# A change to a kernel

A Trainium2 kernel in Tile. Each change is traced through the code before it is run; then its result is given, and at the end why.

## The inputs

From the reference program:

~~~python
D_MODEL = 1024
BATCH = 1
SEQ = 512
DEPTH = 1
GDN_HEADS = 8
GDN_DK = 128
GDN_DV = 128
GDN_CONV = 4
GDN_CHUNK = 64
DIL_PATTERN = ((128, 1), (512, 4), (2048, 16))
DIL_HEADS_PER_GROUP = 4
DIL_HD = 128
DIL_BLOCK = 128
N_EXPERTS = 64
TOP_K = 8
N_GROUPS = 8
TOPK_GROUPS = 4
D_EXPERT = 256
D_SHARED = 256
ROUTE_SCALE = 2.5
MOE_TOKEN_BLOCK = 512
EPS = 1e-6
GDN_QK_W = GDN_HEADS * GDN_DK
GDN_V_W = GDN_HEADS * GDN_DV
N_DIL_GROUPS = len(DIL_PATTERN)
DIL_HEADS = N_DIL_GROUPS * DIL_HEADS_PER_GROUP
DIL_W = DIL_HEADS * DIL_HD
DIL_OUT_W = DIL_HEADS_PER_GROUP * DIL_HD
SPLIT_WIDTHS = (GDN_QK_W, GDN_QK_W, GDN_V_W, GDN_V_W, GDN_HEADS, GDN_HEADS,
                DIL_W, DIL_W, DIL_W, D_MODEL, D_MODEL)
IN_W = sum(SPLIT_WIDTHS)
SPLIT_OFFSETS = tuple(sum(SPLIT_WIDTHS[:i + 1]) for i in range(len(SPLIT_WIDTHS) - 1))
kernel_name = "hybrid_gdn_dilated_moe_adaln"
_drawn_inputs = setup_inputs
def setup_inputs(seed: int = 0) -> dict:
    key = jax.random.key(seed)
    ks = jax.random.split(key, 24)
    L, D, E = DEPTH, D_MODEL, N_EXPERTS
    nrm = lambda k, shape, scale: jax.random.normal(k, shape, jnp.float32) * scale
    dt = jnp.exp(jax.random.uniform(ks[7], (L, GDN_HEADS), jnp.float32, math.log(1e-3), math.log(1e-1)))
    return {
        "x": nrm(ks[0], (BATCH, SEQ, D), 1.0),
        "c": nrm(ks[1], (BATCH, D), 1.0),
        "w_ada": nrm(ks[2], (L, D, 6 * D), 0.5 * D ** -0.5),
        "b_ada": nrm(ks[3], (L, 6 * D), 0.02),
        "g_mix": 1.0 + nrm(ks[4], (L, D), 0.05),
        "w_in": nrm(ks[5], (L, D, IN_W), D ** -0.5),
        "gdn_conv_w": nrm(ks[6], (L, GDN_CONV, 2 * GDN_QK_W + GDN_V_W), 0.5),
        "gdn_a_log": jnp.log(jax.random.uniform(ks[8], (L, GDN_HEADS), jnp.float32, 1.0, 16.0)),
        "gdn_dt_bias": dt + jnp.log(-jnp.expm1(-dt)),
        "gdn_norm_g": 1.0 + nrm(ks[9], (L, GDN_DV), 0.05),
        "dil_q_norm_g": 1.0 + nrm(ks[10], (L, DIL_HD), 0.05),
        "dil_k_norm_g": 1.0 + nrm(ks[11], (L, DIL_HD), 0.05),
        "w_up_gdn": nrm(ks[12], (L, GDN_V_W, D), GDN_V_W ** -0.5),
        "w_up_dil": nrm(ks[13], (L, DIL_OUT_W, D), DIL_OUT_W ** -0.5),
        "w_out": nrm(ks[14], (L, D, D), D ** -0.5),
        "g_ffn": 1.0 + nrm(ks[15], (L, D), 0.05),
        "w_router": nrm(ks[16], (L, D, E), D ** -0.5),
        "router_bias": nrm(ks[17], (L, E), 0.01),
        "w_exp_gate": nrm(ks[18], (L, E, D, D_EXPERT), D ** -0.5),
        "w_exp_up": nrm(ks[19], (L, E, D, D_EXPERT), D ** -0.5),
        "w_exp_down": nrm(ks[20], (L, E, D_EXPERT, D), D_EXPERT ** -0.5),
        "w_sh_gate": nrm(ks[21], (L, D, D_SHARED), D ** -0.5),
        "w_sh_up": nrm(ks[22], (L, D, D_SHARED), D ** -0.5),
        "w_sh_down": nrm(ks[23], (L, D_SHARED, D), D_SHARED ** -0.5),
    }
def setup_inputs(seed=0):
    import zlib
    import numpy as np
    out = dict(_drawn_inputs(seed))
    spreads = {}
    factors = {'gdn_norm_g': 3.615, 'dil_q_norm_g': 8.0, 'dil_k_norm_g': 7.662}
    for name, (base, spread) in spreads.items():
        noise = np.random.default_rng([zlib.crc32(name.encode()), seed]).standard_normal(out[name].shape)
        drawn = base * np.exp(spread * noise) if base else spread * noise
        out[name] = __import__('jax').numpy.asarray(drawn.astype(out[name].dtype))
    for name, factor in factors.items():
        out[name] = (out[name] * factor).astype(out[name].dtype)
    return out
~~~

## The kernel

This version passes the check below. Parts that the changes do not touch are left out, as marked.

~~~python
from contextlib import ExitStack
import concourse.bass as bass
import concourse.tile as tile
from concourse import mybir
from concourse._compat import with_exitstack
from concourse.masks import make_identity
F32 = mybir.dt.float32
F32R = mybir.dt.float32r
BF16 = mybir.dt.bfloat16
I32 = mybir.dt.int32
AF = mybir.ActivationFunctionType
ALU = mybir.AluOpType
# ... lines 13 to 15 left out
P = 128
T = 512
D = 1024
KD = D // P
M = 64
NT = T // P
EPS = 1e-6
H = 8
# ... lines 24 to 30 stand in the diff
NJ = 31
TRIPLES = (5, 11, 17)
BIG = 1e30
BACK = (10, 12, 13, 16, 18, 19, 22, 24)
HALVES = ((0, 4), (4, 8))
THIRDS = ((0, 3), (3, 6), (6, 8))
QUARTERS = ((0, 2), (2, 4), (4, 6), (6, 8))
ORDER = "Q0 V0 Z0 Z1 Q1 x0 i0 V14 c0 V24 c1 Q24 Z2 c2 V3 Q3 Z3 c3".split()
C_K, C_Q, C_V, C_Z, C_BA = 1024, 0, 2048, 3072, 4096
C_DQ, C_DK, C_DV, C_GA, C_GB = 4112, 5648, 7184, 8720, 9744
class Fixed:
    def __init__(self, tiles):
        self.tiles = tiles
        self.turn = {tag: 0 for tag in tiles}
    def tile(self, shape, dt, name=None, tag=None, bufs=None):
        ts = self.tiles[tag]
        self.turn[tag] += 1
        return ts[(self.turn[tag] - 1) % len(ts)]
def take(pool, specs):
    tiles = {}
    for tag, (shape, dt, bufs) in specs.items():
        tiles[tag] = []
        for _ in range(bufs):
            t = pool.tile(shape, dt, name="fx", tag=tag, bufs=bufs)
            tiles[tag].append(t)
    return Fixed(tiles)
class Builder:
    def __init__(self, ctx, tc, A, out, dbg=None, stop=None):
        self.ctx, self.tc, self.nc = ctx, tc, tc.nc
        self.A, self.out, self.dbg, self.stop = A, out, dbg or {}, stop
        self.const = ctx.enter_context(tc.tile_pool(name="const", bufs=1))
        self.ring = ctx.enter_context(tc.tile_pool(name="ring", bufs=2))
        self.dram = ctx.enter_context(tc.tile_pool(name="scratch", bufs=1, space=DRAM))
        self.psum = ctx.enter_context(tc.tile_pool(name="psum", bufs=2, space=PSUM))
# ... lines 65 to 93 left out
        self.waiting = [[n - 1, g] for n, g in self.waiting if n > 1]
# ... lines 95 to 102 left out
    def raw4(self):
        t = self.ring.tile([P, 1024], F32, name="raw4", tag="raw4", bufs=4)
        return t
    def split8(self, src, kd, n, pool_half=False):
        nc = self.nc
        hi = self.ring.tile([P, 2048], F32R, name="hi8", tag="hi8", bufs=2)
        lo = self.ring.tile([P, 2048], F32R, name="lo8", tag="lo8", bufs=2)
        half = kd * n // 2
        for j in range(2):
# ... lines 112 to 114 left out
            nc.scalar.copy(hi[:, s], raw)
            eng = nc.gpsimd if pool_half and j else nc.vector
            eng.tensor_sub(lo[:, s], raw, hi[:, s].bitcast(F32))
        hv = hi[:, : kd * n].rearrange("p (k n) -> p k n", n=n)
        lv = lo[:, : kd * n].rearrange("p (k n) -> p k n", n=n)
        return hv, lv
    def w_in_block(self, c0, pool_half=False):
        src = self.A["w_in"][0].rearrange("(k p) f -> p k f", p=P)[:, :, c0 : c0 + 256]
        return self.split8(src, KD, 256, pool_half)
    def mm3(self, out, ls, rs, kd, part=None):
        for k in part or range(kd):
            last = self.mm3_step(out, [ls(s, k) for s in range(2)], [rs(s, k) for s in range(2)], k, kd)
        return last
    def mm3_step(self, out, l, r, k, kd):
# ... lines 129 to 131 left out
        return nc.tensor.matmul(out, l[1], r[0], start=False, stop=(k == kd - 1)).ins
    def transpose(self, out, in_):
        n = in_.shape[0]
        return self.nc.tensor.transpose(out=out, in_=in_, identity=self.ident[:n, :n]).ins
    def sqrt(self, out, in_):
        self.nc.gpsimd.tensor_tensor(out, in_, self.pw[:, 1:2].to_broadcast(list(in_.shape)), op=ALU.pow)
    def rsqrt(self, out, in_):
        return self.nc.gpsimd.tensor_tensor(out, in_, self.pw[:, 0:1].to_broadcast(list(in_.shape)), op=ALU.pow).ins
    def constants(self):
# ... lines 141 to 151 left out
        A = self.A
        self.vr = c.tile([P, P], F32, name="vr")
        nc.vector.memset(self.vr, 0.0)
        nc.scalar.dma_start(self.vr[0:48, :], A["b_ada"][0].rearrange("(t f) -> t f", f=P))
        nc.scalar.dma_start(self.vr[48:56, :], A["g_mix"][0].rearrange("(t f) -> t f", f=P))
        cc = c.tile([P, KD], F32, name="cc")
        nc.scalar.dma_start(cc, A["c"][0].rearrange("(p k) -> p k", k=KD))
# ... lines 159 to 163 left out
    def vectors(self):
        nc, c = self.nc, self.const
        ps = self.ps_tp()
        self.transpose(ps[:, 0:P], self.vr)
        self.vt = c.tile([P, P], F32, name="vt")
        return nc.vector.tensor_copy(self.vt, ps[:, 0:P]).ins
    def more_vectors(self):
        nc, c, A = self.nc, self.const, self.A
        cvr = c.tile([96 + 3, P], F32, name="cvr")
        nc.sync.dma_start(cvr[0:96], A["gdn_conv_w"][0].rearrange("j (t c) -> (j t) c", c=P))
        for x, name in enumerate(("gdn_norm_g", "dil_q_norm_g", "dil_k_norm_g")):
            nc.sync.dma_start(cvr[96 + x : 97 + x], A[name])
        ps = self.ps_tp()
# ... lines 177 to 185 left out
    def ada_load(self, c0):
        src = self.A["w_ada"][0].rearrange("(p k) f -> p k f", k=KD)
# ... lines 188 to 193 left out
    def ada_block(self, c0):
        nc = self.nc
        w = self.ada_load(c0)
        acc = self.ring.tile([P, 256], F32, name="acc", tag="acc", bufs=2)
        nc.vector.tensor_scalar_mul(acc, w(0), self.cs[:, 0:1])
        for k in range(1, KD):
            nc.vector.scalar_tensor_tensor(acc, w(k), self.cs[:, k : k + 1], acc, op0=ALU.mult, op1=ALU.add)
        return acc
    def ada_columns(self, pool, idx, b, ps):
        nc = self.nc
        w = self.ada_load(idx * D + b * 256)
        cs = lambda k: self.cs[:, k : k + 1]
        acc = self.ring.tile([P, 256], F32, name="acc", tag="acc", bufs=2)
        prod = pool.tile([P, 4, 256], F32, name="prod", tag="uu", bufs=2)
        nc.vector.tensor_scalar_mul(acc, w(0), cs(0))
        for k in range(1, 4):
            dve = nc.vector.scalar_tensor_tensor(acc, w(k), cs(k), acc, op0=ALU.mult, op1=ALU.add)
# ... lines 211 to 214 left out
        accs = acc, prod[:, 0]
        for j in range(2):
            for x, acc in enumerate(accs):
                pe = nc.tensor.matmul(ps[:, j : j + 1], acc[:, j * P : (j + 1) * P], self.ones[:, 0:1], start=(x == 0),
                                      stop=(x == 1))
        return dve.ins, pe.ins
    def ada_rows(self, b):
        nc = self.nc
        idx, bb = 2 + b // 4, b % 4
        acc = self.ada_block(idx * D + bb * 256)
        def done():
            ps = self.ps_mm()
            for j in range(2):
                t = idx * 8 + 2 * bb + j
                o = ps[0:1, j * P : (j + 1) * P]
                nc.tensor.matmul(o, self.ones[:, 0:1], acc[:, j * P : (j + 1) * P], start=True, stop=False)
                nc.tensor.matmul(o, self.ident[:, t : t + 1], self.vr, start=False, stop=True)
            row = self.ring.tile([1, 256], F32, name="row", tag="row", bufs=2)
            nc.scalar.copy(row, ps[0:1, 0:256])
            nc.sync.dma_start(self.modd[idx - 2 : idx - 1, bb * 256 : (bb + 1) * 256], row)
        return done
    def input_stage(self, pool):
        nc, A = self.nc, self.A
# ... lines 238 to 240 left out
        for i in range(NT):
            xt = self.opool.tile([P, D], F32, name="xt", tag="o4", bufs=4)
            nc.sync.dma_start(xt, A["x"][0, i * P : (i + 1) * P, :])
            sq = pool.tile([P, D], F32, name="sq", tag="kdec", bufs=4)
            ss = pool.tile([P, 1], F32, name="ss", tag="ss1", bufs=2)
            nc.scalar.activation(sq, xt, AF.Square, scale=float(D) ** -0.5, accum_out=ss)
# ... lines 247 to 323 left out
        self.pe, self.waiting, self.chain, self.free = [pe], [], iter(()), True
    def gate_weights(self, pool):
        nc, A = self.nc, self.A
# ... lines 327 to 333 left out
    def gdn_gates(self, pool):
        nc, A = self.nc, self.A
        ps = self.early[2]
# ... lines 337 to 339 left out
    def gdn_rates(self, pool, baT):
        nc, A = self.nc, self.A
# ... lines 342 to 526 left out
        ps = self.ps_tp()
# ... lines 528 to 534 left out
    def gdn_solve(self, pool):
# ... lines 536 to 548 left out
        self.tb = self.dram.tile([P, 32, 32], F32, name="tb")
# ... lines 550 to 564 left out
    def gdn_inverse(self, pool, dq0, pair):
# ... lines 566 to 577 left out
        def second(hh):
            us = slice(hh * NT, hh * NT + NT)
            p2, p3 = bank(), bank()
# ... lines 581 to 657 left out
        for hh, h in heads:
# ... lines 659 to 682 left out
        for hh in range(HALF):
            ov = vn[:, hh * NT : (hh + 1) * NT, :]
            nc.vector.tensor_mul(ov, ov, self.zs[pair][:, :, hh * P : (hh + 1) * P])
    def gdn(self, dq0):
        nc, tc = self.nc, self.tc
        with tc.tile_pool(name="gdn", bufs=1, side="right", reuse_waits="tile") as pool:
# ... lines 689 to 798 left out
    def dil_attend(self, pool, g, pr, qT, kT, vv):
# ... lines 800 to 803 left out
        def scores(i2):
            sc = pool.tile([P, 512], F32, name="sc", tag="sc", bufs=2)
            ps = self.ps_sm()
            if g:
                xs = slice(i2 * 4, i2 * 4 + 4)
                s3 = sc.rearrange("p (x t) -> p x t", t=P)
                p3 = ps.rearrange("p (x t) -> p x t", t=P)
# ... lines 811 to 816 left out
            else:
                xs = slice(i2 * 2, i2 * 2 + 2)
                lo = P if i2 == 0 else 0
                s3 = sc.rearrange("p (x t) -> p x t", t=256)[:, :, lo:256]
                p3 = ps.rearrange("p (x t) -> p x t", t=256)[:, :, lo:256]
# ... lines 822 to 847 left out
        def values(i2):
# ... lines 849 to 857 left out
            return last.ins
# ... lines 859 to 914 left out
    def dil_exchange(self, pool, pr, gs):
# ... lines 916 to 918 left out
        for g in gs:
            sd = self.dram.tile([T, 2, 2], F32, name="sd%d%d" % (g, pr))
            src, dst = (inorder, strided) if g == 0 else (strided, inorder)
            nc.sync.dma_start(src(sd), self.st[g][pr].rearrange("p (i h) x -> p i h x", h=2))
            o = pool.tile([P, 8, 2], F32, name="so%d%d" % (g, pr))
            nc.sync.dma_start(o.rearrange("p (i h) x -> p i h x", h=2), dst(sd))
            self.so[g][pr] = o
    def dil_mix(self, pool, pr):
# ... lines 927 to 942 left out
        hi = self.opool.tile([P, 2, T], F32R, name="ybh", tag="o4", bufs=4)
        lo = self.opool.tile([P, 2, T], F32R, name="ybl", tag="o4", bufs=4)
        for hh in range(2):
# ... lines 946 to 949 left out
            nc.scalar.copy(yb.rearrange("p (l r) -> p l r", r=4), pb.rearrange("p (r l) -> p l r", r=4))
# ... lines 951 to 954 left out
            nc.scalar.copy(hi[:, hh, :], yb)
            nc.vector.tensor_sub(lo[:, hh, :], yb, hi[:, hh, :].bitcast(F32))
        self.ybT.append((hi, lo))
# ... lines 958 to 968 left out
    def dilated(self, ypool, dq0):
        nc, tc = self.nc, self.tc
        qkv = self.first
        with tc.tile_pool(name="dil", bufs=1, side="right", reuse_waits="tile") as pool:
# ... lines 973 to 991 left out
    def merge(self, pool):
# ... lines 993 to 995 left out
        A = self.A
        ug = A["w_up_gdn"][0].rearrange("(k p) f -> p k f", p=P)
        ud = A["w_up_dil"][0].rearrange("(k p) f -> p k f", p=P)
        def yb(s, k):
            return self.ybT[k // 2][s][:, k % 2, :]
        for m2 in range(4):
            cs = slice(m2 * 256, m2 * 256 + 256)
            parts = [[None, None], [None, None]]
            for a in range(2):
                w = self.w_in_block((C_GA, C_GB)[a] + m2 * 256)
                gates = []
                for j in range(2):
                    ps = self.ps_mm()
                    self.mm3(ps, lambda s, k: w[s][:, k, j * P : (j + 1) * P], lambda s, k: self.hT[s][:, k, :], KD)
# ... lines 1010 to 1014 left out
                for j in range(2):
                    ps = self.ps_mm()
                    rs = (lambda s, k: self.yaT[s][:, k, :]) if a == 0 else yb
                    self.mm3(ps, lambda s, k: w[s][:, k, j * P : (j + 1) * P], rs, kd)
                    nc.vector.scalar_tensor_tensor(gates[j], gates[j], 1.0, ps, op0=ALU.add, op1=ALU.mult)
                    parts[a][j] = gates[j]
            for j in range(2):
# ... lines 1022 to 1025 left out
                hi, lo = [mT[s][m // 4][:, m % 4, :] for s in range(2)]
                nc.scalar.copy(hi, x)
                nc.vector.tensor_sub(lo, x, hi.bitcast(F32))
        self.mT = mT
    def meta_constants(self, late):
        nc, c = self.nc, self.meta
        A = self.A
        wr = self.raw4()[:, 0 : KD * E].rearrange("p (k e) -> p k e", e=E)
        nc.sync.dma_start(wr, A["w_router"][0].rearrange("(p k) e -> p k e", k=KD))
        self.wr = late.tile([P, KD, 2, E], F32R, name="wr", tag="wr", bufs=1)
        nc.scalar.copy(self.wr[:, :, 0], wr)
        nc.vector.tensor_sub(self.wr[:, :, 1], wr, self.wr[:, :, 0].bitcast(F32))
        self.rb = c.tile([P, E], F32, name="rb")
        nc.sync.dma_start(self.rb, A["router_bias"][0].partition_broadcast(P))
# ... lines 1040 to 1042 left out
        self.gt2 = self.opool.tile([P, D], F32, name="gt2", tag="o4", bufs=4)
# ... lines 1044 to 1067 left out
                              self.ipf.to_broadcast([P, NT * NQ]))
        nc.gpsimd.memset(self.rv[:, :, :, 2:3], 1.0)
        nc.gpsimd.memset(self.rv[:, :, NPAIR : NPAIR + NS, 6:9], 0.0)
        self.maskb = c.tile([P, NT, E], BF16, name="maskb")
        self.pre = c.tile([P, NT + 1, E], BF16, name="pre")
        nc.gpsimd.memset(self.pre[:, 0, :], 0.0)
        self.pre2 = c.tile([P, NT + 1, 2, NPAIR], BF16, name="pre2")
        nc.gpsimd.memset(self.pre2[:, 0], 0.0)
# ... lines 1076 to 1084 stand in the diff
        nc.vector.tensor_scalar(self.ranks[:, 1, 0:NPAIR], self.iota[0:E, 0:NPAIR], -1.0, float(2 * NPAIR - 1),
                                op0=ALU.mult, op1=ALU.add)
        nc.vector.tensor_copy(self.ranks[:, :, NPAIR + NS : NQ],
                              self.iota[0:E, 0 : 2 * NO].rearrange("e (s q) -> e s q", s=2))
        self.keyr = c.tile([E, E], F32, name="keyr")
        self.keyc = c.tile([E, 1], F32, name="keyc")
        for k, v in ((self.keyr, self.iota[0:E, 0:E]), (self.keyc, self.ipf[0:E])):
            nc.vector.tensor_scalar(k, v, NS - 0.5, -1e6, op0=ALU.is_lt, op1=ALU.mult)
# ... lines 1093 to 1096 left out
        self.wexp = [A["w_exp_gate"][0].rearrange("e (p k) f -> e p (k f)", k=KD),
                     A["w_exp_up"][0].rearrange("e (p k) f -> e p (k f)", k=KD),
                     A["w_exp_down"][0].rearrange("e (p j) d -> e p (j d)", j=2)]
    def route(self, a, b):
        nc, n = self.nc, b - a
        th = self.thr[:, a:b]
        sel4 = self.ring.tile([P, NT, E], F32, name="r_sel", tag="row", bufs=2)
        g8 = self.ring.tile([P, NT, 8, 8], F32, name="r_g8", tag="row", bufs=2)
        sel = sel4[:, 0:n]
        nc.vector.scalar_tensor_tensor(sel, th, 0.5, self.rb[:, None, :].to_broadcast([P, n, E]), op0=ALU.mult,
# ... lines 1107 to 1137 left out
        nc.vector.tensor_tensor(self.comb[:, a:b], self.comb[:, a:b], sm[:, :, 0:1].to_broadcast([P, n, E]),
# ... lines 1139 to 1146 left out
    def positions(self):
        nc = self.nc
        qs = slice(NPAIR, NPAIR + NS)
        self.split3([self.rv[:, :, qs, 3 + x] for x in range(3)], self.comb[:, :, 0:NS],
                    self.sp3[:, :, 0, 0:NS])
        ps = self.ps_tp()
        o = ps[:, 0 : NT * NS].rearrange("p (i q) -> p i q", q=NS)
        nc.tensor.matmul(o, self.strict, self.maskb[:, :, 0:NS], start=True, stop=False)
        nc.tensor.matmul(o, self.onesb, self.pre[:, 0:NT, 0:NS], start=False, stop=True)
        nc.vector.scalar_tensor_tensor(self.posm[:, :, qs], o, 1.0, self.maskb[:, :, 0:NS], op0=ALU.add,
                                       op1=ALU.mult)
    def pair_experts(self):
        nc, c = self.nc, self.meta
        pc = self.ps_tp()
        nc.tensor.matmul(pc[0:E, 0:1], self.pre[:, NT, :], self.onesb[:, 0:1], start=True, stop=True)
        nc.tensor.matmul(pc[0:E, 1 : 1 + E], self.onesb[:, 0:E], self.pre[:, NT, :], start=True, stop=True)
        kc, kr = self.keyc, self.keyr
        nc.vector.scalar_tensor_tensor(kc, pc[0:E, 0:1], 64.0, kc, op0=ALU.mult, op1=ALU.add)
        nc.vector.scalar_tensor_tensor(kr, pc[0:E, 1 : 1 + E], 64.0, kr, op0=ALU.mult, op1=ALU.add)
        rank = c.tile([E, 1], F32, name="rank")
        nc.vector.scalar_tensor_tensor(kr, kr, kc, self.ones[0:E, 0:E], op0=ALU.is_gt, op1=ALU.mult, accum_out=rank)
        self.perm = c.tile([E, 2, NQ], F32, name="perm")
        nc.vector.tensor_scalar(self.perm, self.ranks, rank, None, op0=ALU.is_equal)
        pi = self.ps_tp()
        nc.tensor.matmul(pi[0:1, 0 : 2 * NQ], self.ipf[0:E], self.perm.rearrange("e s q -> e (s q)"),
# ... lines 1172 to 1174 left out
    def pair_weights(self):
        nc, c = self.nc, self.meta
        ct = self.dq0.tile([P, T], F32, name="ct", tag="qn", bufs=1)[0:E].rearrange("e (i t) -> e i t", t=P)
        pt = self.ps_tp()
        for i in range(NT):
            self.transpose(pt[0:E, i * P : (i + 1) * P], self.comb[:, i, :])
        nc.scalar.copy(ct, pt[0:E].rearrange("e (i t) -> e i t", t=P))
        n2 = 2 * NPAIR
        pw = self.ps_tp()
        for i in range(NT):
            nc.tensor.matmul(pw[:, i * n2 : (i + 1) * n2], ct[:, i, :], self.perm[:, :, 0:NPAIR], start=True, stop=True)
        w4 = pw[:, 0 : NT * n2].rearrange("p (i s q) -> p i s q", i=NT, s=2)
        nc.scalar.copy(self.wab, w4)
        mk = self.mk = c.tile([P, NT, 2, NPAIR], BF16, name="mk")
        nc.vector.tensor_single_scalar(mk, w4, 0.0, op=ALU.not_equal)
        nc.vector.tensor_tensor(mk[:, :, 0], mk[:, :, 0], mk[:, :, 1], op=ALU.is_gt)
    def pair_rows(self):
        nc, c, mk = self.nc, self.meta, self.mk
        n2 = 2 * NPAIR
        pre = self.pre2
        for i in range(NT):
            nc.vector.tensor_tensor(pre[:, i + 1], pre[:, i], mk[:, i], op=ALU.add)
        po = self.ps_tp()
        o = po[:, 0 : NT * n2]
        o4 = o.rearrange("p (i s q) -> p i s q", i=NT, s=2)
        flat = lambda x: x.rearrange("p i s q -> p (i s q)")
        nc.tensor.matmul(o, self.strict, flat(mk), start=True, stop=False)
        nc.tensor.matmul(o, self.onesb, flat(pre[:, 0:NT]), start=False, stop=True)
        cnt = po[:, NT * n2 : NT * n2 + n2]
        nc.tensor.matmul(cnt, self.onesb, pre[:, NT].rearrange("p s q -> p (s q)"), start=True, stop=True)
        u = self.sp3
        nc.vector.scalar_tensor_tensor(u, o4, 1.0, mk, op0=ALU.add, op1=ALU.mult)
        pos = self.posm[:, :, 0:NPAIR]
        cb = c.tile([P, 2, NPAIR], F32, name="cb")
        nc.vector.tensor_scalar(cb[:, 0], cnt[:, NPAIR:n2], float(M), None, op0=ALU.min)
        nc.vector.tensor_scalar(cb[:, 1], cnt[:, NPAIR:n2], -float(M), 0.0, op0=ALU.add, op1=ALU.max)
        bc = lambda x: cb[:, x : x + 1].to_broadcast([P, NT, NPAIR])
        nc.vector.tensor_tensor(pos, mk[:, :, 0], bc(0), op=ALU.mult)
        nc.vector.tensor_tensor(pos, pos, u[:, :, 0], op=ALU.add)
        t = u[:, :, 0]
        nc.vector.scalar_tensor_tensor(t, pos, P + 0.5, bc(1), op0=ALU.is_gt, op1=ALU.mult)
        nc.vector.tensor_tensor(pos, pos, t, op=ALU.add)
        nc.vector.tensor_scalar(t, u[:, :, 1], M + 0.5, float(P - M), op0=ALU.is_gt, op1=ALU.mult)
        nc.vector.tensor_tensor(pos, pos, t, op=ALU.add)
        nc.vector.tensor_tensor(pos, pos, u[:, :, 1], op=ALU.add)
        rw = self.rv[:, :, 0:NPAIR, 3:9].rearrange("p i q (s x) -> p i s q x", x=3)
        for s in range(2):
            self.split3([rw[:, :, s, :, x] for x in range(3)], self.wab[:, :, s], u[:, :, s])
    def over_rows(self):
        nc, c = self.nc, self.meta
        qs = slice(NPAIR + NS, NQ)
        ov = c.tile([P, NT, 2, NO], BF16, name="ov")
        po = self.posm[:, :, 0 : 2 * NO].rearrange("p i (s q) -> p i s q", s=2)
        mb = self.mk[:, :, 1, 0 : 2 * NO].rearrange("p i (s q) -> p i s q", s=2)
        nc.vector.tensor_single_scalar(ov, po, P + 0.5, op=ALU.is_gt)
        nc.vector.tensor_tensor(ov, ov, mb, op=ALU.is_gt)
        nc.vector.scalar_tensor_tensor(po, ov, 0.5, po, op0=ALU.is_lt, op1=ALU.mult)
        mo = self.mo = c.tile([P, NT, NO], BF16, name="mo")
        nc.vector.tensor_tensor(mo, ov[:, :, 0], ov[:, :, 1], op=ALU.max)
        for s in range(2):
            nc.vector.tensor_tensor(self.rv[:, :, qs, 3 + 3 * s : 6 + 3 * s], self.rv[:, :, s * NO : s * NO + NO, 3:6],
                                    ov[:, :, s, :, None].to_broadcast([P, NT, NO, 3]), op=ALU.mult)
        ps = self.ps_tp()
        flat = lambda x: x.rearrange("p i q -> p (i q)")
        nc.tensor.matmul(ps[:, 0 : NT * NO], self.strict, flat(mo), start=True, stop=False)
        for i in range(1, NT):
            nc.tensor.matmul(ps[:, i * NO : NT * NO], self.onesb, flat(mo[:, 0 : NT - i]), start=False,
                             stop=(i == NT - 1))
        o = ps[:, 0 : NT * NO].rearrange("p (i q) -> p i q", q=NO)
        nc.vector.scalar_tensor_tensor(self.posm[:, :, qs], o, 1.0, mo, op0=ALU.add, op1=ALU.mult)
    def split_flat(self, src, hi, lo):
        nc = self.nc
        for j in range(2):
            s = slice(j * 1024, j * 1024 + 1024)
            raw = self.raw4()
            nc.sync.dma_start(raw, src[:, s])
            nc.scalar.copy(hi[:, s], raw)
            nc.vector.tensor_sub(lo[:, s], raw, hi[:, s].bitcast(F32))
        return hi, lo
    def output_stage(self, late, ypool, dq0):
        nc, A = self.nc, self.A
        self.dq0 = dq0
        mT = self.mT
        wo = A["w_out"][0].rearrange("(k p) f -> p k f", p=P)
        def t4(tag, name):
            x = dq0.tile([P, D], F32, name=name, tag=tag, bufs=1)
# ... lines 1261 to 1267 left out
        nc.sync.dma_start(shift, A["g_ffn"][0].partition_broadcast(P))
        nc.vector.scalar_tensor_tensor(gain, gain, 1.0, shift, op0=ALU.add, op1=ALU.mult)
        nc.sync.dma_start(shift, self.modd[1].partition_broadcast(P))
        self.x2 = ypool.tile([P, NT, D], F32, name="x2", tag="y16", bufs=2)
        nc.sync.dma_start(self.x2, A["x"][0].rearrange("(i p) d -> p i d", p=P))
        wa = [self.split8(wo[:, :, b * 256 : b * 256 + 256], KD, 256) for b in range(2)]
        wb = [self.hpool.tile([P, KD, T], F32R, name="wob%d" % s, tag="t16", bufs=2) for s in range(2)]
        for b in range(2):
            cs = slice(b * 256, b * 256 + 256)
            for j in range(2):
# ... lines 1278 to 1280 left out
                nc.scalar.copy(wb[0][:, ks, cs], raw)
                nc.vector.tensor_sub(wb[1][:, ks, cs], raw, wb[0][:, ks, cs].bitcast(F32))
        ss = [[self.meta.tile([P, 1], F32, name="ss%d%d" % (i, n), tag="ss%d%d" % (i, n), bufs=1) for n in range(2)]
              for i in range(NT)]
        def half(i, n):
            ls = lambda s, k: mT[s][k // 4][:, k % 4, i * P : (i + 1) * P]
            ps = self.ps_mm()
            if n == 0:
                for b in range(2):
                    self.mm3(ps[:, b * 256 : b * 256 + 256], ls, lambda s, k: wa[b][s][:, k, :], KD)
            else:
                self.mm3(ps, ls, lambda s, k: wb[s][:, k, :], KD)
# ... lines 1293 to 1298 left out
            nc.scalar.activation(junk, x2, AF.Square, scale=float(D) ** -0.5, accum_out=ss[i][n])
            if n == 1:
                nc.scalar.dma_start(self.acc[i * P : (i + 1) * P, :], self.x2[:, i, :])
# ... lines 1302 to 1315 left out
        def turn(i):
            hp = hps[i]
            if 1 <= i <= 2:
                x = late.tile([P, 2, 2, 4, P], F32R, name="xs", tag="mT0%d" % (i - 1), bufs=1)
                xh, xl = [[x[:, s, kk] for kk in range(2)] for s in range(2)]
            else:
                xh, xl = [[late.tile([P, 4, P], F32R, name="xs", tag="gt%d" % s, bufs=2) for _ in range(2)]
                          for s in range(2)]
            for kk in range(2):
# ... lines 1325 to 1328 left out
                p3 = pt.rearrange("p (k t) -> p k t", t=P)
                nc.scalar.copy(xh[kk], p3)
                nc.vector.tensor_sub(xl[kk], p3, xh[kk].bitcast(F32))
            xs[i] = lambda s, k: (xh, xl)[s][k // 4][:, k % 4, :]
        def router(i):
            lg = self.ps_sm()
            for k in range(KD):
                parts = [(lg[:, 0 : 2 * E], 0, self.wr[:, k]), (lg[:, 0:E], 1, self.wr[:, k, 0])]
                for m, (o, s, r) in enumerate(parts if k < KD - 1 else parts[::-1]):
                    nc.tensor.matmul(o, xs[i](s, k), r, start=(k + m == 0), stop=(k + m == KD))
            t = self.thr[:, i]
            nc.vector.tensor_copy(t, lg[:, E : 2 * E])
            nc.vector.tensor_add(t, t, lg[:, 0:E])
            self.hold = nc.scalar.activation(t, t, AF.Tanh, scale=0.5).ins
        ths = {}
        def shared_up(i):
            au = self.ps_sm()
            for a in range(2):
                self.mm3(au[:, a * 256 : a * 256 + 256], xs[i],
# ... lines 1348 to 1359 stand in the diff
        for i in range(NT):
            half(i, 0)
        half(0, 1)
        half(1, 1)
        ring8 = lambda: [self.ring.tile([P, 2048], F32R, name=tag, tag=tag, bufs=2) for tag in ("hi8", "lo8")]
# ... lines 1365 to 1371 stand in the diff
        norm(1)
        half(3, 1)
        turn(1)
        router(0)
        norm(2)
        norm(3)
        shared_up(0)
        turn(2)
        router(1)
        turn(3)
        router(2)
        router(3)
        self.route(0, NT)
        shared_up(1)
        self.positions()
        self.make_jobs()
# ... lines 1388 to 1408 stand in the diff
        nc = self.nc
        p, tag, bufs = pools[0]
        th = p.tile([P, 256], F32, name="sw_t", tag=tag, bufs=bufs)[0:M]
        both = self.fx.tile([P, T], F32, tag="part")[0:M]
        nc.scalar.copy(both, au[M : 2 * M])
        for j in range(2):
            cs = slice(j * 256, j * 256 + 256)
            nc.vector.tensor_add(both[:, cs], au[0:M, cs], both[:, cs])
        self.gate_ins = [nc.scalar.activation(th, both[:, 0:256], AF.Silu).ins,
                         nc.vector.scalar_tensor_tensor(th, th, comb[0:M], both[:, 256:512], op0=ALU.mult,
                                                        op1=ALU.mult).ins]
        return th
    def gated(self, pools, au, comb):
        nc = self.nc
        p, tag, bufs = pools[0]
        th = p.tile([P, 256], F32, name="sw_t", tag=tag, bufs=bufs)
        self.gate_ins = [nc.scalar.activation(th, au[:, 0:256], AF.Silu).ins,
                         nc.vector.scalar_tensor_tensor(th, th, comb, au[:, 256:512], op0=ALU.mult, op1=ALU.mult).ins]
        return th
    def turned(self, pools, th):
        nc = self.nc
        ps = self.ps_sm()
        rows = th.shape[0]
        for j in range(2):
            self.transpose(ps[:, j * P : j * P + rows], th[:, j:256:2])
        if rows < P:
            hh = self.fx.tile([P, 2, P], F32, tag="sw_s")
# ... lines 1436 to 1453 stand in the diff
        for i in range(NT):
            eng.tensor_scalar(oh[:, i, :], iota, col(i)[0], None, op0=ALU.is_equal)
        def sums():
            for i in range(NT):
                nc.tensor.matmul(ps(), oh[:, i, :], col(i)[1], start=(i == 0), stop=(i == NT - 1))
        return sums
    def make_jobs(self):
        self.jobs = [(NPAIR + e, [(e, 0)]) for e in range(NS)]
        self.pairs = []
        def weights(s, u):
            self.pairs.append(s * NQ + u)
            return NS + len(self.pairs) - 1
        q = 0
        for u in range(2 * NO, NPAIR):
            if u - 2 * NO in TRIPLES:
                v = q + NO
                b, a, c, d = weights(1, q), weights(0, q), weights(0, v), weights(1, v)
                self.jobs += [(q, [(b, 1), (a, 0)]), (NPAIR + NS + q, [(a, 0), (c, 1)]), (v, [(c, 0), (d, 1)])]
                q += 1
            self.jobs.append((u, [(weights(0, u), 0), (weights(1, u), 1)]))
    def group(self, k):
        if k < NS:
            return 0, 0, NS
        g = (k - NS) // 4
        return g + 1, NS + 4 * g, min(NS + 4 * g + 4, len(self.jobs))
    def tile_slot(self, k, eng, ps=None):
        nc = self.nc
        q = self.jobs[k][0]
# ... lines 1482 to 1490 left out
        def rest():
            sums()
            if ps is None:
                nc.scalar.copy(m[:, x, :], bank[0])
            elif k + 1 == end:
                nc.scalar.copy(m.rearrange("p k x -> p (k x)"), ps[:, 0 : 9 * (end - first)])
            if k + 1 == end:
                self.slot_out(m, self.idx[:, first:end], self.cmb[:, first:end])
        return rest
    def group_slots(self, k):
        ps = self.ps_tp()
        for x in range(k, self.group(k)[2]):
            self.tile_slot(x, self.nc.vector, ps)()
# ... lines 1504 to 1511 left out
    def expert_tiles(self, late, dq0):
        nc = self.nc
        rx = [late.tile([P, 2, 1024], F32, name="rx", tag="mT1%d" % x, bufs=1) for x in range(2)]
        self.raws = [rx[x // 2][:, x % 2] for x in range(4)] + [None] * 4
        self.turn = 0
        sw = late.tile([P, 4, 2, P], F32, name="sw", tag="wr", bufs=1)
        nc.gpsimd.memset(sw[:, 2:4], 0.0)
        self.fx = Fixed({"part": [late.tile([P, T], F32, name="part", tag="gt0", bufs=2) for _ in range(2)],
                         "xs": [late.tile([P, 4, P], F32R, name="xs", tag="gt1", bufs=2) for _ in range(2)],
                         "sw_f": [sw[:, x] for x in range(2)], "sw_s": [sw[:, 2 + x] for x in range(2)]})
        self.fx.turn["xx"] = 0
        self.xg = []
        for tag in ("dq", "dk"):
            x = dq0.tile([P, D], F32, name="xg", tag=tag, bufs=1)
            nc.gpsimd.memset(x, 0.0)
            self.xg.append(x)
        self.wt, self.wd = [None] * 2, [None] * 4
        self.ys = []
    def weight_set(self, w):
        t = self.wt
        if t[w % 2] is None:
            wpool, tag = ((self.hpool, "t16"), (self.ypool, "y16"))[w % 2]
            t[w % 2] = [wpool.tile([P, 2, 2, 4, 256], F32R, name="w" + tag, tag=tag, bufs=2) for _ in range(2)]
        return t[w % 2]
# ... lines 1536 to 1542 stand in the diff
        x = self.turn % 8
        self.turn += 1
        if self.raws[x] is None:
            self.raws[x] = self.raw4()
        return self.raws[x]
    def gate_up_weights(self, w, load):
        nc = self.nc
        g = self.weight_set(w)
        for j in range(2):
            for a in range(2):
                raw = self.raw_tile()
                load(raw, a, j)
                def split(a=a, j=j, raw=raw):
                    rv = raw.rearrange("p (k f) -> p k f", f=256)
                    gh, gl = [g[j][:, s, a] for s in range(2)]
                    with ExitStack() as c:
                        for i in ([self.hold] if w == 1 and self.hold else self.turn_ins if w >= 3 else
                                  self.gate_ins if w == 2 and j == 1 else []):
                            c.enter_context(self.tc.issue_after(i))
                        nc.scalar.copy(gh, rv)
# ... lines 1563 to 1569 left out
    def down_weights(self, w, load):
        d = self.down_tile(w)
        for j in range(2):
            load(d[:, j * 1024 : j * 1024 + 1024], 2, j)
    def gather(self, n, idx):
        xg = self.xg[n % 2]
        ap = bass.IndirectOffsetOnAxis(ap=idx, axis=0)
        self.gather_ins = self.nc.gpsimd.indirect_dma_start(out=xg, out_offset=None, in_=self.h2d, in_offset=ap,
                                                            bounds_check=T - 1, oob_is_err=False).ins
        return xg
    def scatter(self, idx, y):
        self.nc.gpsimd.indirect_dma_start(out=self.acc, out_offset=bass.IndirectOffsetOnAxis(ap=idx, axis=0), in_=y,
                                          in_offset=None, bounds_check=T - 1, oob_is_err=False, compute_op=ALU.add)
    def tile_rows(self, xg):
        nc = self.nc
        xx = [self.fx.tile([P, 4, 2, P], F32R, tag="xx") for _ in range(2)]
        for kk in range(2):
# ... lines 1587 to 1590 left out
            p3 = pt.rearrange("p (k t) -> p k t", t=P)
            nc.scalar.copy(xx[kk][:, :, 0], p3)
            nc.vector.tensor_sub(xx[kk][:, :, 1], p3, xx[kk][:, :, 0].bitcast(F32))
        return xx
    def second_rows(self, x):
        xs = [self.fx.tile([P, 4, P], F32R, tag="xs") for _ in range(2)]
        for kk in range(2):
            self.nc.scalar.copy(xs[kk].rearrange("p k (s r) -> p k s r", s=2), x[kk][:, :, :, 0:M].bitcast(F32))
        return xs
    def gate_up(self, x, w, mid, second=False):
        nc = self.nc
        g = self.weight_set(w)
        au = self.ps_sm()
        o = au.rearrange("p (a f) -> p a f", a=2)
# ... lines 1605 to 1615 left out
            nc.tensor.matmul(o, l[0], r[0], start=(k == 0), stop=False)
            nc.tensor.matmul(o, l[0], r[1], start=False, stop=False)
            nc.tensor.matmul(o, l[1], r[0], start=False, stop=(k == KD - 1))
        return au
    def down(self, ps, hh, w, first, last):
        nc = self.nc
        d = self.down_tile(w)
        for k in range(2):
# ... lines 1624 to 1630 stand in the diff
        slots, rows, x, out = {}, {}, {}, {}
        sw = ((self.ring, "acc", 2), (self.fx, "sw_f", 2))
        def begin(n):
            if n < len(tiles):
                slots[n] = prepare(n)
                rows[n] = self.gather(n, slots[n][0])
                ahead(n)
        def weights(kind, w):
            if w in final:
                kind(w, lambda raw, a, j: load(w, raw, a, j))
        def finish(e, hh):
# ... lines 1642 to 1644 left out
            last = a == len(tiles[n]) - 1
            self.down(out[n], hh, w, a == 0, last)
            if last:
# ... lines 1648 to 1652 left out
                self.scatter(slots[n][0], y)
# ... lines 1654 to 1656 left out
        if between[0]:
            between[0]()
        begin(0)
        begin(1)
        if between[1]:
            between[1]()
# ... lines 1663 to 1667 left out
        for e, (n, a, w, s) in enumerate(flat):
            if a == 0 and e:
                begin(n + 2)
            if a == len(tiles[n]) - 1 and n + 1 < len(tiles):
                x[n + 1] = self.tile_rows(rows.pop(n + 1))
            if e + 1 < len(flat) and flat[e + 1][2] in seconds and not w in seconds:
                xs = self.second_rows(x[flat[e + 1][0]])
            hh = []
            def mid():
                if e:
                    hh.append(self.turned(sw, th))
# ... lines 1679 to 1681 left out
            second = w in seconds
            au = self.gate_up(xs if second else x[n], w, mid, second)
            th = (self.gated_second if second else self.gated)(sw, au, slots[n][1][:, s : s + 1])
            if second and e + 1 < len(flat) and flat[e + 1][2] in seconds:
                xs = self.second_rows(x[flat[e + 1][0]])
            if e >= 2 and final[flat[e - 2][2]] == e - 2:
                weights(self.down_weights, flat[e - 2][2] + 2)
            if final[w] == e:
# ... lines 1690 to 1702 stand in the diff
        if len(self.ys) < 2:
            if self.ys:
                y = self.dq0.tile([P, D], F32, name="y", tag="dv", bufs=1)
            else:
                y = self.opool.tile([P, D], F32, name="y", tag="o4", bufs=4)
            self.ys.append(y)
        return self.ys[self.yturn % 2 - 1]
    def experts(self, between):
        nc = self.nc
        self.xreg = {}
        later = []
        def prepare(n):
            if later:
                later.pop()()
            return self.idx[:, n : n + 1], self.cmb[:, n]
        def load(w, raw, a, j):
            if w < NS:
                with self.behind():
                    self.load_ins = nc.sync.dma_start(raw, self.wexp[a][w][:, j * 1024 : j * 1024 + 1024]).ins
            else:
# ... lines 1723 to 1729 stand in the diff
                self.extra_table()
        seconds = [NS + x for x, u in enumerate(self.pairs) if u >= NQ]
        self.run([ws for _, ws in self.jobs], prepare, load, ahead, between, seconds)
        self.overflow()
    def dyn_load(self, w, number, raw, a, j):
        nc = self.nc
        if (a, j) == (0, 0):
            with self.behind():
                self.xreg[w % 2] = nc.values_load(number, engines=(mybir.EngineType.SP,), min_val=0, max_val=E - 1)
        src = self.wexp[a][bass.ds(self.xreg[w % 2], 1), :, j * 1024 : j * 1024 + 1024]
        with self.behind():
            self.load_ins = nc.sync.dma_start(raw, src.rearrange("o p f -> p (o f)")).ins
    def behind(self):
        return self.tc.issue_after(self.load_ins) if self.load_ins else ExitStack()
    def extra_table(self):
        nc, c = self.nc, self.meta
        cu = c.tile([P, 2, NQ], BF16, name="o_cu")
        nc.vector.tensor_tensor(cu[:, 0, 0:NPAIR], self.pre2[:, NT, 0], self.pre2[:, NT, 1], op=ALU.add)
        nc.vector.tensor_copy(cu[:, 0, NPAIR : NPAIR + NS], self.pre[:, NT, 0:NS])
        nc.vector.memset(cu[:, 1], 0.0)
        nc.vector.tensor_copy(cu[:, 1, 0:NPAIR], self.pre2[:, NT, 1])
        co = cu[:, 0, NPAIR + NS : NQ]
# ... lines 1752 to 1754 left out
        ps = self.ps_tp()
        for s in range(2):
            nc.tensor.matmul(ps[0:NQ, 3 * s : 3 * s + 1], cu[:, s], self.onesb[:, 0:1], start=True, stop=True)
        for s in range(2):
            nc.tensor.matmul(ps[0:NQ, 1 + s : 2 + s], self.perm[:, s], self.ipf[0:E],
                             start=True, stop=True)
        ids = c.tile([NQ, 2], F32, name="o_ids")
        nc.vector.tensor_scalar(ids[:, 0:1], self.ipf[0:NQ], -float(NPAIR), 0.0, op0=ALU.add, op1=ALU.max)
        nc.vector.scalar_tensor_tensor(ids[:, 0:1], self.ipf[0:NQ], NPAIR + NS - 0.5, ids[:, 0:1], op0=ALU.is_lt,
# ... lines 1764 to 1806 left out
        nc.vector.tensor_scalar(bu, bu, 1.0, float(P), op0=ALU.add, op1=ALU.mult)
# ... lines 1808 to 1818 left out
    def extra_slot(self, u):
        nc, c = self.nc, self.meta
        oh = self.ring.tile([P, 256], F32, name="o_oh", tag="acc", bufs=2)[:, 0:NQ]
# ... lines 1822 to 1839 left out
        ps = self.ps_tp()[:, 0:9]
        self.slot(lambda: ps, lambda i: (pos[:, i : i + 1], rv[:, i, :]), nc.gpsimd, self.iota1)()
        nc.scalar.copy(m[:, 0, :], ps)
        self.slot_out(m, idx, cmb)
        return idx, cmb[:, 0]
    def overflow(self):
        nc, tc = self.nc, self.tc
        ps = [P, 512]
        self.ring = take(self.ring, {"row": ([P, NT, P], BF16, 2),
                                     "acc": ([P, 256], F32, 2)})
        self.psum = take(self.psum, {"mm": (ps, F32, 3), "tp": (ps, F32, 2), "sm": (ps, F32, 3)})
        self.meta = take(self.meta, {"o_pos": ([P, NT], F32, 2), "o_rv": ([P, NT, 9], BF16, 2),
                                     "o_rw": ([P, NT, 9], F32, 2), "o_idx": ([P, 1], I32, 4),
                                     "o_cmb": ([P, 1, 2], F32, 4)})
        def block(b, w0):
            n = nc.values_load(self.bits[:, b : b + 1], min_val=0, max_val=16)
            with tc.If(n > 0):
                self.run([[(2 * x, 0), (2 * x + 1, 1)] for x in range(1 << b)], lambda x: self.extra_slot(w0 + x),
# ... lines 1858 to 1863 left out
def hybrid_kernel(ctx, tc, A, out, dbg=None, stop=None):
    b = Builder(ctx, tc, A, out, dbg, stop)
    nc = tc.nc
    dq0 = ctx.enter_context(tc.tile_pool(name="dq0", bufs=1))
    b.modd = b.dram.tile([4, D], F32, name="modd")
    b.h2d = b.dram.tile([T, D], F32, name="h2d")
    b.acc = out[0]
    b.opool = ctx.enter_context(tc.tile_pool(name="opool", bufs=2, side="right", reuse_waits="tile"))
# ... lines 1872 to 1876 left out
    b.meta = ctx.enter_context(tc.tile_pool(name="meta", bufs=1, reuse_waits="tile"))
    late = ctx.enter_context(tc.tile_pool(name="late", bufs=1, side="right", reuse_waits="tile"))
    b.merge(late)
    b.meta_constants(late)
    b.output_stage(late, b.ypool, dq0)
_INS = ["x", "c", "w_ada", "b_ada", "g_mix", "w_in", "gdn_conv_w", "gdn_a_log", "gdn_dt_bias", "gdn_norm_g",
        "dil_q_norm_g", "dil_k_norm_g", "w_up_gdn", "w_up_dil", "w_out", "g_ffn", "w_router", "router_bias",
        "w_exp_gate", "w_exp_up", "w_exp_down", "w_sh_gate", "w_sh_up", "w_sh_down"]
def kernel(**inputs):
# ... lines 1886 to 1894 left out
    out = nc.dram_tensor("out_0_dram", (1, T, D), F32, kind="ExternalOutput").ap()
# ... lines 1896 to 1899 left out
~~~

## The check

Each version is built for the chip and then run in the instruction-level simulator with its race detector on. The run must end, and the outputs must be finite and agree with the reference within bounds. A version can fail by a data race, a semaphore race, a deadlock, NaN or inf, wrong values, a read of memory that it has not written, or a refusal by the build. The simulator fills memory that was never written with NaN and refuses most reads of bytes that still belong to an earlier tile. Tile gives a tile its slot at its first write; tiles of one tag take their slots in the order in which the code first writes them, while other ready work may be reordered; a deadlock over slots is found when the kernel is built.

## Change 1, to the kernel above

~~~diff
--- before.py
+++ after.py
@@ -24,7 +24,7 @@
 DK = 128
 HALF = 2
 E = 64
-NS = 2
+NS = 4
 NPAIR = (E - NS) // 2
 NO = 3
 NQ = NPAIR + NS + NO
@@ -1076,9 +1076,9 @@
         tb = self.opool.tile([P, 1024], F32, name="tb", tag="o4", bufs=4)
         self.comb = tb[:, 0:256].rearrange("p (i e) -> p i e", e=E)
         self.posm = tb[:, 256 : 256 + NT * NQ].rearrange("p (i q) -> p i q", q=NQ)
-        self.sp3 = tb[:, 400 : 400 + NT * 2 * NPAIR].rearrange("p (i s q) -> p i s q", i=NT, s=2)
-        self.wab = tb[:, 656 : 656 + NT * 2 * NPAIR].rearrange("p (i s q) -> p i s q", i=NT, s=2)
-        self.thr = tb[:, 400 : 400 + NT * E].rearrange("p (i e) -> p i e", e=E)
+        self.sp3 = tb[:, 404 : 404 + NT * 2 * NPAIR].rearrange("p (i s q) -> p i s q", i=NT, s=2)
+        self.wab = tb[:, 660 : 660 + NT * 2 * NPAIR].rearrange("p (i s q) -> p i s q", i=NT, s=2)
+        self.thr = tb[:, 404 : 404 + NT * E].rearrange("p (i e) -> p i e", e=E)
         self.ranks = c.tile([E, 2, NQ], F32, name="ranks")
         nc.vector.memset(self.ranks, -1.0)
         nc.vector.tensor_copy(self.ranks[:, 0, 0:NPAIR], self.iota[0:E, 0:NPAIR])
@@ -1348,12 +1348,13 @@
                          lambda s, k: sgu[a][s][:, k * 256 : k * 256 + 256], KD)
             ths[i] = self.gated(((self.meta, "sh_t", 2) if i < 2 else (self.ring, "acc", 2),), au, 1.0)
         def shared_down(i):
-            hh = self.turned((None, (late, "sh_h", 1), (late, "sh_l", 1)), ths[i])
+            hh = self.turned((None, (late, "sh_h", 1)), ths[i])
             y = dq0.tile([P, D], F32, name="ysh", tag="dv", bufs=1) if i % 2 else wt.rearrange("p n t -> p (n t)")
             for n in range(2):
                 ps = self.ps_mm()
-                self.mm3(ps, lambda s, k: hh[s][:, k, :],
-                         lambda s, k: sd[s][:, k * D + n * 512 : k * D + n * 512 + 512], 2)
+                for k in range(2):
+                    c = k * D + n * 512
+                    nc.tensor.matmul(ps, hh[:, k, :], sd[:, c : c + 512], start=(k == 0), stop=(k == 1))
                 cs = slice(n * 512, n * 512 + 512)
                 nc.vector.tensor_mul(y[:, cs], ps, self.gt2[:, cs])
             self.scatter(self.rows[:, i : i + 1], y)
@@ -1365,7 +1366,8 @@
         su = ypool.tile([P, 2, 2048], F32R, name="shu", tag="y16", bufs=2)
         sgu = [self.split_flat(A[n][0].rearrange("(p k) f -> p (k f)", k=KD), *t)
                for n, t in (("w_sh_gate", ring8()), ("w_sh_up", [su[:, s] for s in range(2)]))]
-        sd = self.split_flat(A["w_sh_down"][0].rearrange("(p j) d -> p (j d)", j=2), *ring8())
+        sd = self.ring.tile([P, 2048], F32, name="sd", tag="hi8", bufs=2)
+        nc.sync.dma_start(sd, A["w_sh_down"][0].rearrange("(p j) d -> p (j d)", j=2))
         norm(0)
         half(2, 1)
         turn(0)
@@ -1388,21 +1390,26 @@
         self.expert_tiles(late, dq0)
         def slots():
             self.group_slots(0)
+        def rest():
             shared_up(2)
             self.pair_experts()
             shared_up(3)
-            self.pair_weights()
-            shared_down(0)
-            self.pair_rows()
-            shared_down(1)
-        def rest():
             xx = [late.tile([P, 2, 4, 2, P], F32R, name="xx", tag="mT0%d" % x, bufs=1) for x in range(2)]
             self.fx.tiles["xx"] = [xx[x // 2][:, x % 2] for x in range(4)]
-        def pairs():
-            shared_down(2)
-            self.group_slots(NS)
-            shared_down(3)
-        self.experts((slots, rest, pairs, self.over_rows))
+        def pairs(e):
+            if e == 0:
+                self.pair_weights()
+                shared_down(0)
+                self.pair_rows()
+            elif e == 1:
+                shared_down(1)
+                self.group_slots(NS)
+            elif e == 2:
+                shared_down(2)
+                self.over_rows()
+            elif e == 3:
+                shared_down(3)
+        self.experts((slots, rest, pairs))
     def swiglu(self, pools, au, comb):
         return self.turned(pools, self.gated(pools, au, comb))
     def gated_second(self, pools, au, comb):
@@ -1436,18 +1443,10 @@
             pv = ps[:, 0:256].rearrange("p (j t) -> p j t", t=P)[:, :, 0:rows]
             self.turn_ins = [nc.scalar.copy(hh[:, :, 0:rows], pv).ins]
             return hh
-        if len(pools) == 2:
-            p, tag, bufs = pools[1]
-            hh = p.tile([P, 2, P], F32, name="sw_f", tag=tag, bufs=bufs)
-            self.turn_ins = [nc.scalar.copy(hh, ps[:, 0:256].rearrange("p (j t) -> p j t", t=P)).ins]
-            return hh
         p, tag, bufs = pools[1]
-        hi = p.tile([P, 2, P], F32R, name="sw_h", tag=tag, bufs=bufs)
-        p, tag, bufs = pools[2]
-        lo = p.tile([P, 2, P], F32R, name="sw_l", tag=tag, bufs=bufs)
-        p3 = ps[:, 0:256].rearrange("p (j t) -> p j t", t=P)
-        self.turn_ins = [nc.scalar.copy(hi, p3).ins, nc.vector.tensor_sub(lo, p3, hi.bitcast(F32)).ins]
-        return hi, lo
+        hh = p.tile([P, 2, P], F32, name="sw_f", tag=tag, bufs=bufs)
+        self.turn_ins = [nc.scalar.copy(hh, ps[:, 0:256].rearrange("p (j t) -> p j t", t=P)).ins]
+        return hh
     def slot(self, ps, col, eng, iota):
         nc = self.nc
         oh = self.ring.tile([P, NT, P], BF16, name="oh", tag="row", bufs=2)
@@ -1536,7 +1535,7 @@
     def down_tile(self, w):
         t = self.wd
         if t[w % 4] is None:
-            tag = ("hi8", "lo8")[w % 2]
+            tag = ("lo8", "lo8", "hi8", "hi8")[w % 4]
             t[w % 4] = self.ring.tile([P, 2048], F32, name="wd", tag=tag, bufs=2)
         return t[w % 4]
     def raw_tile(self):
@@ -1624,7 +1623,7 @@
             for n in range(2):
                 c = k * D + n * 512
                 nc.tensor.matmul(ps[n], hh[:, k, :], d[:, c : c + 512], start=first and k == 0, stop=last and k == 1)
-    def run(self, tiles, prepare, load, ahead=lambda n: None, between=(None,) * 4, seconds=()):
+    def run(self, tiles, prepare, load, ahead=lambda n: None, between=(None,) * 3, seconds=()):
         nc = self.nc
         flat = [(n, a, w, s) for n, ws in enumerate(tiles) for a, (w, s) in enumerate(ws)]
         final = {w: e for e, (n, a, w, s) in enumerate(flat)}
@@ -1690,13 +1689,12 @@
                 weights(self.gate_up_weights, w + 2)
             if e == 0:
                 weights(self.down_weights, 1)
-                if between[2]:
-                    between[2]()
+            if between[2]:
+                between[2](e)
+            if e == 0:
                 begin(2)
             if e:
                 finish(e - 1, hh[0])
-            if e == 1 and between[3]:
-                between[3]()
         finish(len(flat) - 1, self.turned(sw, th))
     def ytile(self):
         self.yturn = getattr(self, "yturn", 0) + 1
@@ -1723,7 +1721,7 @@
                 u = self.pairs[w - NS]
                 self.dyn_load(w, self.wi[:, u : u + 1], raw, a, j)
         def ahead(n):
-            if n >= 2 and n + 4 < len(self.jobs):
+            if n >= NS and n + 4 < len(self.jobs):
                 with self.tc.issue_after(self.gather_ins):
                     later.append(self.tile_slot(n + 4, nc.vector))
             if n == 16:
~~~

### Trace

1. The diff, hunk by hunk.
 - `NS = 4`: NPAIR goes 31 to 30, NQ 36 to 37, and the jobs list changes.
 - `tb` offsets: `sp3` and `thr` at 404, `wab` at 660, in one `o4` tile.
 - `shared_down`: one fp32 `hh` (late, `sh_h`), one fp32 `sd`, two matmuls per half into a `ps_mm` bank.
 - `sd`: one `hi8` tile loaded by a single sync DMA, instead of an `hi8`/`lo8` split.
 - `slots`/`rest`/`pairs(e)`: `shared_up(2)`, `pair_experts` and `shared_up(3)` move to `rest`. `pair_weights`, `pair_rows`, `group_slots(NS)`, `over_rows` and the four `shared_down` calls are spread over e = 0 to 3.
 - `turned`: the hi/lo branch is removed.
 - `down_tile`: tags become lo8, lo8, hi8, hi8.
 - `run`: `between` has three entries; `between[2](e)` is called every trip, before `begin(2)` and `finish`.
 - `ahead`: the threshold is `n >= NS`.

2. `tb` layout. `comb` is 0:256. `posm` is 4*37 = 148 floats, 256:404. `thr` is 404:660. `sp3` is 4*2*30 = 240 floats, 404:644. `wab` is 660:900, inside 1024. `sp3` shares bytes with `thr`, as before, and `wab` starts exactly where `thr` ends. No overlap is introduced.

3. Jobs. There are 4 singles, then u = 6..29 (24 jobs) plus 3*3 extra for TRIPLES, so 37 = NQ. Group 0 is jobs 0..3, then 4..7, 8..11, and the last group is job 36 alone. `group_slots(NS)` makes 4..7. `ahead(4)` starts slot 8, and `prepare(5)` finishes it. Slots 8..11 finish at `prepare(5)` to `prepare(8)`, and the last of these runs `slot_out` before `idx[:, 8:9]` is returned. `ahead(32)` starts slot 36, finished at `prepare(33)`. The counts agree.

4. Is each table written before its reader? Trip e = 1 calls `begin(3)`, e = 2 calls `begin(4)`, e = 3 calls `begin(5)`. `group_slots(NS)` is traced in `pairs(1)`, before `begin(4)`. The first triple, at u = 11, gives job 9, whose slot starts in `ahead(5)` at e = 3; `over_rows` is traced at e = 2. `pair_rows` at e = 0 precedes `group_slots(NS)`. `self.perm` comes from `pair_experts` in `rest`, before `pair_weights`. Weight 4 is first loaded at e = 2, after `pair_experts`. Program order is right for the tables.

5. New operands. `sd` and `hh` are both F32, SBUF operands of `nc.tensor.matmul`, each output half is 512 fp32, one bank, and k runs 0 then 1 with start and stop set accordingly. This is legal, and the Trainium skill's PSUM page puts one matmul output within one bank of 512 fp32. `hh` is written by the scalar copy from PSUM, which ScalarE can read.

6. The `hi8`/`lo8` rotation, two slots each. The `hi8` order is wa0, wa1, gate-hi, `sd`, `wd[2]`, `wd[3]`. `wd[3]` is loaded at e = 3 by `weights(self.down_weights, flat[e - 2][2] + 2)`, traced before `pairs(3)` runs `shared_down(3)`, the last reader of `sd`. Does that close a cycle? `shared_down(3)` needs `ths[3]`, `sd`, `gt2`, PSUM and `sh_h`. Nothing printed makes those depend on the `wd[3]` load, so the scheduler may place it first. By itself this is a wait, not a cycle. On `lo8`, `wd[1]` is loaded at e = 0 after all `shared_up` calls, which closes.

7. The `acc` tag of the ring has two slots. `ths[i] = self.gated(((self.meta, "sh_t", 2) if i < 2 else (self.ring, "acc", 2),), au, 1.0)` puts `ths[2]` and `ths[3]` there. In `run`, `sw = ((self.ring, "acc", 2), (self.fx, "sw_f", 2))`, so each expert `th` is an `acc` tile too. Order of first writes: `ths[2]`, `ths[3]` (both in `rest`), then `th` of e = 0, `th` of e = 1, and so on. Both slots are held until the transposes in `shared_down(2)` and `shared_down(3)` have read them.
 Is `th` of e = 0 then stuck? Its first write is `nc.scalar.activation(th, au[:, 0:256], AF.Silu)`. It must wait for `shared_down(2)` (e = 2) or `shared_down(3)` (e = 3). Reordering those ahead is the only way out.

8. Can `shared_down(2)` move ahead? Its first instruction goes through `turned`: `ps = self.ps_sm()` then `self.transpose(ps[:, j * P : j * P + rows], ...)`. That tile's first write has a place in the `sm` order. By hand:
 - e = 0: `au` of `gate_up`, then `shared_down(0)`.
 - e = 1: `mid` calls `hh.append(self.turned(sw, th))`, the transpose of e = 0's `th`; also this trip's `au`; then `shared_down(1)`.
 - e = 2: `au` and the transpose of e = 1's `th`, then `shared_down(2)`.
 - e = 3: the same, then `shared_down(3)`.
 `mid` is handed to `gate_up`; the line that calls it is left out, but `finish(e - 1, hh[0])` in the same trip needs its result, so it is traced inside trip 1 and before `pairs(1)`.

9. The edges.
 - `th`(e = 0) waits for an `acc` slot, freed by the transposes of `shared_down(2)` or `shared_down(3)`.
 - Either writes an `sm` tile that must be first written after the `sm` tile of `turned(sw, th)` in trip 1, because tiles of one tag are first written in code order.
 - That `sm` tile is first written by a transpose that reads `th`(e = 0).
 So `th`(0) waits for `shared_down(2)`, which waits for `turned(th(0))`, which waits for `th(0)`. This is a cycle whatever the number of `sm` banks, since it rests on order, not on count.

10. Testing the opposite: did the earlier code have this cycle? There `pairs` ran `shared_down(2)` and `shared_down(3)` at e = 0, after `gate_up` and before trip 1's `turned`. The `sm` order was au(0), `shared_down(2)`, `shared_down(3)`, `turned(th(0))`. au(0) needs only x and weights, so both `shared_down` calls could be pulled ahead of `th`(0), freeing the slots. The move to e = 2 and e = 3 is what places `turned(th(0))` between.
 Could `ths[2]` be freed otherwise? Its only reader after `gated` is `self.turned((None, (late, "sh_h", 1)), ths[i])` in `shared_down`. `ps_sm` itself is in a left-out part, but `overflow` names an `sm` PSUM tag beside `mm` and `tp`, and both users call the same method.

11. Remaining places. The xx tiles take `mT00`/`mT01` after `shared_up(2)`, the last reader of `xs[2]`; `xs[1]` was last read in `shared_up(1)`. `overflow` calls `run` with the default `(None,) * 3`, and `between[2]` is tested before the call. These close.

12. Weighing. Step 6's wait on `wd[3]` is only possible trouble. The cycle of step 9 holds on every schedule that keeps tag order, and it is met when slots are assigned at build, before any value or race could appear. The forecast is a deadlock over the two `acc` slots, found by the build.

Verdict before the run: it deadlocks (chance of passing: 6 in 100).

### Result

The version deadlocked.

~~~text
DeadlockException: Deadlock detected!
Tile sw_t_9109 (needed by I-9110, InstActivation from kernel.py::1432) is waiting for a slot of tag 'acc' of pool 'ring' (bufs=2); all of that tag's slots are held by sw_t_8965, sw_t_9030.
Tile oh_9717 (needed by I-9718, InstTensorScalarPtr from kernel.py::1454) is waiting for a slot of tag 'row' of pool 'ring' (bufs=2); all of that tag's slots are held by oh_9450, oh_9563.
Tile ps_tp_9554 (needed by I-9555, InstMatmult from kernel.py::1457) is waiting for a slot of tag 'tp' of pool 'psum' (bufs=2); all of that tag's slots are held by ps_tp_9455, ps_tp_9462.
If the tiles on a line above must be live at the same time, raise bufs= for their tag or give some of them another tag.
  line 1894, in kernel: with tile.TileContext(nc) as tc:
~~~

## Trying a fix

Steps 7 to 9 found this: `sw_t_8965` and `sw_t_9030` are `ths[2]` and `ths[3]` in both `acc` slots, and `sw_t_9109` is the first expert's `th`. The `row` and `tp` lines likely follow. Step 11 missed `dv`: `ysh` of `shared_down(3)` would follow the lasting `y` of `finish(1)`.

~~~diff
--- before.py
+++ after.py
@@ -1400,14 +1400,13 @@
             if e == 0:
                 self.pair_weights()
+                shared_down(2)
+                self.pair_rows()
+                shared_down(3)
+            elif e == 1:
                 shared_down(0)
-                self.pair_rows()
-            elif e == 1:
-                shared_down(1)
                 self.group_slots(NS)
             elif e == 2:
-                shared_down(2)
+                shared_down(1)
                 self.over_rows()
-            elif e == 3:
-                shared_down(3)
         self.experts((slots, rest, pairs))
     def swiglu(self, pools, au, comb):
~~~

Blocks 2 and 3 now free both `acc` slots before any `sm` tile that depends on the first expert's `th`. Blocks 0 and 1 hold `sh_t` of `meta`, so they can wait until e = 1 and e = 2. Both `ysh` tiles precede the lasting `dv` tile, and `sd` is done before `wd[3]`. No space is added. Left-out tile lifetimes, notably that of `wt`, and a fault hidden until now are the remaining risks; a pass is likelier. Chance of passing: 77 in 100.

The patched version passed the check.

The run confirms that the build now orders this code and that the outputs pass; the patched version was not run on a chip. The patch cures the fault. It gives up `shared_down` at e == 3 and puts two of the calls in trip 0. No run tested the `dv` order alone, and that part rests on `finish` lines left out, so its deadlock is likely, not shown.

## Why change 1 failed

The deciding rule is the check's own: tiles of one tag are first written in code order, so a reader that frees an `acc` slot by writing an `sm` tile cannot pass an earlier `sm` tile whose first write reads the tile that waits for that slot. Before the change `pairs` ran both calls at e == 0, ahead of trip 1's `turned`, which protected the same `acc` line.

For `dv` the rule is the slot count: with `bufs=1`, a later tile waits until the earlier one has had its last use, and `ytile` keeps its `y` in `self.ys` for later jobs. The old order likely protected this too, with every `ysh` traced before the first `finish`.

On a chip. The build stops while the instructions are being ordered, so no program exists and nothing reaches a chip.

The trace in hindsight. The forecast was right, by the right cause. Step 7 found the `acc` holders, and steps 8 and 9 closed the cycle through the `sm` order.

Step 6's list of what `shared_down(3)` needs is too short, and step 11 closes too early: `ysh` of that call also needs the one slot of `dv`. If `finish` calls `ytile` once per job, as its left-out lines most likely do, the second `y` takes that slot in trip 2, before `ysh` at e == 3. That is probably a second deadlock, which the message does not list.

Recounted: 4 + 24 + 9 = 37 jobs, and the last view in `tb`, `wab`, ends at column 900 of 1024.

Step 8 inferred the call of `mid` from `finish(e - 1, hh[0])`, and step 10 took `ps_sm` as the `sm` tag; the message's `acc` line fits both. The message also lists `row` and `tp`, which the trace did not foresee. Step 6's open wait, `wd[3]` on `sd`, does not appear there; in the patched version the last reader of `sd` is `shared_down(1)` at e == 2, traced before that load at e == 3.

To carry over. When a reader is moved later in the code, check whether its input or output tile shares a tag with tiles that the code it is moved behind needs or keeps, and whether a tile that the reader writes now comes after one of the same tag whose first write reads such a tile.
